# A change to a kernel

A Trainium2 kernel in Tile. Each change is traced through the code before it is run; then its result is given, and at the end why.

## The inputs

From the reference program:

~~~python
D_MODEL = 1024
BATCH = 1
SEQ = 512
DEPTH = 1
FOX_HEADS = 8
FOX_HEAD_DIM = 64
FOX_WIDTH = FOX_HEADS * FOX_HEAD_DIM
DIFF_HEADS = 4
DIFF_QK_DIM = 64
DIFF_V_DIM = 2 * DIFF_QK_DIM
DIFF_WIDTH = DIFF_HEADS * DIFF_V_DIM
BRANCH_WIDTH = 512
N_BRANCHES = 2
BLOCK_Q = 128
ROPE_THETA = 10000.0
NORM_EPS = 1e-6
SUBLN_EPS = 1e-5
SPLIT_SIZES = [
    FOX_WIDTH,
    FOX_WIDTH,
    FOX_WIDTH,
    FOX_HEADS,
    FOX_WIDTH,
    DIFF_HEADS * 2 * DIFF_QK_DIM,
    DIFF_HEADS * 2 * DIFF_QK_DIM,
    DIFF_WIDTH,
    DIFF_WIDTH,
    N_BRANCHES * D_MODEL,
]
N_IN = sum(SPLIT_SIZES)
SPLIT_POINTS = [int(v) for v in np.cumsum(SPLIT_SIZES)[:-1]]
MEM_LEN = 256
A_HEADS = 8
A_HEAD_DIM = 64
A_WIDTH = A_HEADS * A_HEAD_DIM
MOBA_BLOCK = 256
MOBA_TOPK = 3
Q_BLOCK = 128
G_HEADS = 4
G_WIDTH = D_MODEL - A_WIDTH
G_HEAD_V = G_WIDTH // G_HEADS
G_KEY_WIDTH = G_WIDTH // 2
G_HEAD_K = G_KEY_WIDTH // G_HEADS
G_GATE_RANK = 16
G_GATE_NORM = 16.0
G_CHUNK = 64
X_HEADS = 4
def setup_inputs(seed=0):
    out = dict(first_inputs(seed))
    for name, value in second_inputs(seed + 1).items():
        if name != "x":
            out[name + "_2"] = value
    return out
def setup_inputs(seed=0):
    import zlib
    import numpy as np
    out = dict(_drawn_inputs(seed))
    spreads = {}
    factors = {'b_gate_2': 3.925,
     'g_norm_2': 4.151,
     'norm_xattn_2': 8.0,
     'norm_mem_2': 8.0,
     'norm_mlp_2': 6.568}
    for name, (base, spread) in spreads.items():
        noise = np.random.default_rng([zlib.crc32(name.encode()), seed]).standard_normal(out[name].shape)
        drawn = base * np.exp(spread * noise) if base else spread * noise
        out[name] = __import__('jax').numpy.asarray(drawn.astype(out[name].dtype))
    for name, factor in factors.items():
        out[name] = (out[name] * factor).astype(out[name].dtype)
    return out
~~~

## The kernel

This version passes the check below. Parts that the changes do not touch are left out, as marked.

~~~python
import math
from contextlib import ExitStack
import numpy as np
import concourse.bass as bass
import concourse.tile as tile
from concourse import mybir
from concourse._compat import with_exitstack
from concourse.masks import make_identity
F32 = mybir.dt.float32
F32R = mybir.dt.float32r
U8 = mybir.dt.uint8
AF = mybir.ActivationFunctionType
ALU = mybir.AluOpType
PSUM = bass.MemoryType.PSUM
DRAM = bass.MemoryType.DRAM
P = 128
T = 512
D = 1024
NT = T // P
BIG = 1e30
# ... lines 21 to 27 left out
class Weave:
    def __init__(self, tc):
        self.tc, self.nc = tc, tc.nc
        self.now, self.last = 0.0, None
        self.streams = []
    def _chain(self, cost):
        ins = self.nc.cur_bb.bb.instructions[-1]
        if self.last is not None:
            self.tc.add_manual_dep(ins, self.last, mybir.DependencyInfo(
                mybir.DependencyClass.NoSync, mybir.DependencyReason.DATA), reason="order")
        self.last = ins.name
        self.now += cost
    def mm(self, o, lhsT, rhs, start, stop):
        self.nc.tensor.matmul(o, lhsT, rhs, start=start, stop=stop)
        n, m = o.free_size(), o.partition_size()
        if rhs.dtype == F32R:
            self._chain(max(n * 0.4219, 107 if m > 64 else 53))
        else:
            self._chain(4 * max(n * 0.4219, 53))
# ... lines 47 to 53 left out
    def add(self, gen, first=False):
        item = [gen, 0.0, None]
        self.streams.insert(0, item) if first else self.streams.append(item)
    def run(self):
        while self.streams:
            soonest = None
            for item in list(self.streams):
                gen, at, ev = item
                if ev is not None:
                    if ev.at is None:
# ... lines 64 to 72 left out
                soonest = at if soonest is None else min(soonest, at)
            else:
                assert soonest is not None, "streams wait for each other"
                assert self.now < 4e6
                IDLE.append((self.now, soonest - self.now))
                self.now = soonest
@with_exitstack
def two_block_kernel(ctx: ExitStack, tc: tile.TileContext, a: dict, out: bass.AP):
# ... lines 81 to 86 left out
    const = ctx.enter_context(tc.tile_pool(name="const", bufs=1))
    wts = ctx.enter_context(tc.tile_pool(name="wts", bufs=4))
    big = ctx.enter_context(tc.tile_pool(name="big", bufs=1))
    small = ctx.enter_context(tc.tile_pool(name="small", bufs=8))
    dram = ctx.enter_context(tc.tile_pool(name="dram", bufs=1, space=DRAM))
# ... lines 92 to 101 left out
    ident = const.tile([P, P], F32, name="ident")
    make_identity(nc, ident)
    ones = const.tile([P, P], F32R, name="ones")
# ... lines 105 to 114 stand in the diff
    def done(name, after=0.0):
        ev(name).at = pe.now + after
    def split(h, l, src, scale=None):
        hf = h.bitcast(F32)
        if scale is None:
            nc.scalar.copy(h, src)
            nc.vector.tensor_tensor(l, src, hf, op=ALU.subtract)
        else:
            nc.scalar.activation(h, src, AF.Copy, scale=scale)
            nc.vector.scalar_tensor_tensor(l, src, scale, hf, op0=ALU.mult, op1=ALU.subtract)
    def pair(pool, shape, tag, bufs=1):
        h = pool.tile(shape, F32R, tag=tag + "_h", name=tag + "_h", bufs=bufs)
        l = pool.tile(shape, F32R, tag=tag + "_l", name=tag + "_l", bufs=bufs)
        return h, l
# ... lines 129 to 136 left out
    def fetch(pool, src, bufs):
        c = src.shape[1]
        raw = pool.tile([P, src.shape[0] // P * c], F32, tag="raw", name="raw", bufs=bufs)
        nc.sync.dma_start(raw.rearrange("p (k c) -> p k c", c=c), src.rearrange("(k p) c -> p k c", p=P))
        return raw
    def load_w(src):
        k, c = src.shape[0] // P, src.shape[1]
        raw = early.pop(0) if early else fetch(wts, src, 2)
        wh = wts.tile([P, k * c], F32R, tag="wh", name="wh")
        wl = wts.tile([P, k * c], F32R, tag="wl", name="wl")
        split(wh, wl, raw)
        loaded.append(tuple(z.rearrange("p (k c) -> p k c", c=c) for z in (wh, wl)))
# ... lines 149 to 151 left out
    def next_w(extra=AHEAD):
        ahead(1 + extra)
        return loaded.pop(0)
    class ProjT:
        def __init__(self, srcT, src, evac, need=(), name=None, lat=None, n=T):
            self.srcT, self.evac, self.need, self.name, self.lat, self.n = srcT, evac, need, name, lat or LATP, n
            self.kts = src.shape[0] // P
            cw = 1024 // self.kts
            self.blocks = [src[:, c:c + cw] for c in range(0, src.shape[1], cw)]
            self.cw = cw
            queue.extend(self.blocks)
        def part(self, acc, w, c, lo, hi):
            (xh, xl), (wh, wl) = self.srcT, w
            for k in range(self.kts):
                pe.mm3(acc[:, lo:hi], wh[:, k, c], wl[:, k, c], xh[:, k, lo:hi], xl[:, k, lo:hi],
                       k == 0, k == self.kts - 1)
                yield 0
        def run(self):
            for e in self.need:
                yield ev(e)
            m = 0
            for _ in self.blocks:
                w = next_w()
                for j in range(self.cw // P):
                    acc = bank()
                    yield from self.part(acc, w, slice(j * P, j * P + P), 0, self.n)
                    self.evac(m, acc[:, :self.n])
                    put(acc)
                    if self.name:
                        done(self.name if len(self.blocks) * self.cw == P else f"{self.name}{m}", self.lat)
                    m += 1
# ... lines 183 to 203 left out
        def __init__(self, srcT, src, evac, need=(), tiles=None, name=None, nt=NT, depth=2, cut=0, knead=None,
                     kts=None, lat=2500.0):
# ... lines 206 to 262 left out
        nc.scalar.activation(junk, src, AF.Square, scale=1.0 / 32, accum_out=ss)
        return ss
    def plus_eps(ss):
        nc.gpsimd.tensor_scalar(ss, ss, 1e-6, None, op0=ALU.add)
        return ss
    def rstd_of(parts):
# ... lines 269 to 271 left out
        else:
            nc.gpsimd.tensor_tensor(ms, ms, parts[0], op=ALU.add)
# ... lines 274 to 276 left out
    def gain(pool, ap, bufs=2):
        g = pool.tile([P, D], F32, tag="gain", name="gain", bufs=bufs)
        nc.scalar.dma_start(g, ap.to_broadcast([P, D]))
        return g
    def norm_t(pool, src, g, dst, t, name, lat, gap=1700.0, parts=None, hot=True):
        xn = pool.tile([P, D], F32, tag="xn", name="xn", bufs=2)
        urgent = tc.high_priority if hot else ExitStack
        with urgent():
            rs = rstd_of(parts or [sumsq(src, xn)])
            for c in (slice(0, 512), slice(512, D)):
                nc.vector.scalar_tensor_tensor(xn[:, c], src[:, c], rs, g[:, c], op0=ALU.mult, op1=ALU.mult)
        yield lat
        for k0 in range(0, 8, 4):
            tp = bank()
            s = slice(t * P, t * P + P)
            with urgent():
                for k in range(4):
                    pe.transpose(tp[:, k * P:k * P + P], xn[:, (k0 + k) * P:(k0 + k + 1) * P], ident)
                split(dst[0][:, k0:k0 + 4, s], dst[1][:, k0:k0 + 4, s], tp.rearrange("p (k s) -> p k s", s=P))
# ... lines 296 to 298 left out
    class Att:
        def __init__(self, pool, wk_bufs, p_bufs, zg_bufs):
            self.pool, self.wk_bufs, self.p_bufs, self.zg_bufs = pool, wk_bufs, p_bufs, zg_bufs
            self.ptt = pair(pool, [P, 2560], "pt")
            self.free = [0, 1]
        def pts(self, j, i, nj=1, step=1, istep=0, w=P):
            return [bass.AP(z.tensor, z.offset + 384 * j + P * i, [list(z.ap[0]), [384 * step + P * istep, nj], [1, w]])
                    for z in self.ptt]
        def row(self, j, b):
            o = 2048 - 384 * j if b else 512 * j
# ... lines 309 to 316 stand in the diff
            th = self.wk("th")
            nc.scalar.activation(th, z, AF.Tanh, scale=0.5)
            zg = self.pool.tile([P, T], F32, tag="zg", name="zg", bufs=self.zg_bufs)
            nc.vector.scalar_tensor_tensor(zg, th, 1.0, z, op0=ALU.add, op1=ALU.mult)
            return zg
        def probs(self, s, n, window):
            p = self.pool.tile([P, T], F32, tag="p", name="p", bufs=self.p_bufs)
            m = small.tile([P, 1], F32, tag="m", name="m")
            nc.vector.tensor_tensor_reduce(out=p[:, :n], in0=s[:, :n], in1=window, scale=1.0, scalar=HUGE,
                                           op0=ALU.add, op1=ALU.min, accum_out=m)
            put(s)
            sm = small.tile([P, 1], F32, tag="sm", name="sm")
            nc.scalar.activation(p[:, :n], p[:, :n], AF.Exp, bias=m, scale=-1.0, accum_out=sm)
            r = small.tile([P, 1], F32, tag="r", name="r")
            nc.vector.reciprocal(r, sm)
            return p, r
        def transposed(self, p, i, b):
# ... lines 334 to 338 left out
                pts = [bass.AP(z.tensor, z.offset + 2048 - 384 * i, [list(z.ap[0]), [512, i + 1], [1, P]])
                       for z in self.ptt]
            else:
# ... lines 342 to 356 stand in the diff
            av = bank()
            vv = [z.rearrange("p (h c) -> p h c", c=P)[:, h, :] for z in v]
            for j in range(NT):
                c = slice(j * P, T)
                ph, pl = self.row(j, b)
                if j == 0:
                    pe.mm(av, vv[0], ph, True, False)
                pe.mm(av[:64, c], vv[j][:, :64], pl, False, False)
                if j > 0:
                    pe.mm(av[:, c], vv[j], ph, False, j == NT - 1)
            self.free.append(b)
            lo = self.wk("lo")
            nc.scalar.copy(lo[:64, :], av[64:, :])
            nc.vector.tensor_tensor(u[part, :], av[:64, :], lo[:64, :], op=ALU.add)
            put(av)
        def values128(self, v, h, b):
            av = bank()
            for j in range(NT):
                c = slice(j * P, T)
                e = slice(h * P, h * P + P)
                pe.mm3(av[:, c], v[0][:, j, e], v[1][:, j, e], *self.row(j, b), j == 0, j == NT - 1)
            self.free.append(b)
# ... lines 379 to 382 left out
        def log_sigmoid(self, zs, shape):
            nas = [self.wk("na")[:shape[0], :shape[1]] for _ in zs]
            for z, na in zip(zs, nas):
# ... lines 386 to 389 left out
            for z, na in zip(zs, nas):
                nc.vector.scalar_tensor_tensor(z, z, 0.0, na, op0=ALU.min, op1=ALU.subtract)
        def head_norms(self, os, gsc, zgs, dst, k0, eps, name):
            lns = []
            for o in os:
                sq = self.wk("sq")
                nc.scalar.activation(sq, o, AF.Square)
                sh, sl = self.wk("sqh", F32R), self.wk("sql", F32R)
                split(sh, sl, sq)
                yield 6500.0
                ms = bank()
                pe.mm(ms, ones, sh, True, False)
                pe.mm(ms, ones, sl, False, True)
                ln = self.wk("ln")
                nc.scalar.activation(ln, ms, AF.Ln, bias=eps)
                put(ms)
                lns.append(ln)
            for h, (o, ln, zg) in enumerate(zip(os, lns, zgs)):
                nc.scalar.activation(ln, ln, AF.Exp, scale=-0.5)
                nc.vector.scalar_tensor_tensor(o, o, gsc, ln, op0=ALU.mult, op1=ALU.mult)
# ... lines 410 to 421 stand in the diff
        def finish():
            o, at, b, _ = out
            yield max(0.0, at - pe.now)
            for e in o.get("vneed", ()):
                yield ev(e)
            yield from o["out"](b) or ()
        for i, u in enumerate(units):
            while nxt < len(units) and nxt <= i + ahead_of:
                w = units[nxt]
                if nxt > i and any(ev(e).at is None or ev(e).at > pe.now for e in w["need"]):
                    break
                for e in w["need"]:
                    yield ev(e)
                with tc.high_priority():
                    pend.append((w["scores"](), pe.now + lat1(w)))
                nxt += 1
                yield 0
            if out is not None and (i - out[3] > behind or "out" in u):
                yield from finish()
                out = None
                yield 0
            st, at = pend.pop(0)
            yield max(0.0, at - pe.now)
            if b is None:
                while not [z for z in free if z or "keep0" not in u or ev(u["keep0"]).at]:
                    yield 300.0
                b = max(free) if "keep0" in u else free[0]
                free.remove(b)
            with tc.high_priority():
                u["turn"](st, b)
            if "out" in u:
                out, b = (u, pe.now + LATO, b, i), None
            yield 0
        yield from finish()
    def v64_evac(v):
        def f(t, acc):
            vv = v[t].rearrange("p (h c) -> p h c", c=P)
            split(vv[:, :, :64], vv[:, :, 64:], acc.rearrange("p (h c) -> p h c", c=64))
        return f
# ... lines 461 to 466 stand in the diff
    def cols(base, t, n=1):
        return w_in[:, base + P * t:base + P * (t + n)]
    def cols2(base, t, n=1):
        return w_in2[:, base + P * t:base + P * (t + n)]
# ... lines 471 to 477 left out
    with tc.tile_pool(name="n1", bufs=2) as n1:
        xts = []
        vb = ProjN(hT, w_in[:, 3080:3592], v128_evac(v3), tiles=[f"h1_{t}" for t in range(NT)], name="vb", depth=4)
        for t in range(NT):
            xt = n1.tile([P, D], F32, tag="xt", name="xt", bufs=4)
            nc.sync.dma_start(xt, x_in[t * P:t * P + P, :])
            xts.append(xt)
            if t == 0:
                g = gain(n1, a["g_pre"])
            early.append(fetch(n1, queue[t], NT))
# ... lines 488 to 493 left out
        def first_norms():
            for t in range(NT):
                yield from norm_t(n1, xts[t], g, hT, t, "h1_", lat=6000.0 if t == 0 else 1000.0, gap=1200.0)
        pe.add(first_norms())
        pe.add(stream([vb]))
        pe.run()
# ... lines 500 to 518 stand in the diff
                pe.mm3(fs[:8, :], wfh[:, k, :], wfl[:, k, :], hT[0][:, k, :], hT[1][:, k, :], k == 0, k == 7)
                yield 0
            cs = att.wk("cs")[:8, :]
            nc.vector.tensor_scalar(cs, fs[:8, :], bf, None, op0=ALU.add)
            put(fs)
            att.log_sigmoid([cs], (8, T))
            one8 = att.wk("one8")[:8, :]
# ... lines 526 to 536 stand in the diff
            lt = att.wk(nm)[:, :64]
            nc.scalar.dma_start(lt, a[nm].to_broadcast([P, 64]))
            lv.append(lt)
        les = []
        for i in range(2):
            ld = a1.tile([P, 1], F32, name=f"ld{i}")
# ... lines 543 to 545 left out
            les.append(ld)
        lam = a1.tile([P, 1], F32, name="lam")
        nc.vector.tensor_tensor(lam, les[0], les[1], op=ALU.subtract)
        lam_init = 0.8 - 0.6 * math.exp(-0.3 * 0)
        nc.vector.tensor_scalar(lam, lam, lam_init, None, op0=ALU.add)
        gs = a1.tile([P, 1], F32, name="gs")
        nc.scalar.dma_start(gs, a["g_subln"].rearrange("o e -> e o"))
# ... lines 553 to 559 stand in the diff
                for b in range(4):
                    nc.sync.dma_start(sw[32 * b:32 * b + 32], raw[32 * (b ^ 1):32 * (b ^ 1) + 32])
# ... lines 562 to 570 stand in the diff
            nc.scalar.dma_start(tab, a["rp_table_2"])
            th, tl = pair(a1, [32, 8], "tabs")
            split(th, tl, tab)
            yield ev("dk0")
            for c, n in ((slice(0, 512), 2), (slice(512, NWIN), 8)):
                w = c.stop - c.start
                raw = att.wk("hot")[:32, :w]
                nc.scalar.dma_start(raw, a["c_hot"][:, c])
                hot = att.wk("hotr", F32R)[:32, :w]
                nc.scalar.copy(hot, raw)
# ... lines 581 to 584 left out
                pe.mm(s[:8, :w], th, hot, True, False)
                pe.mm(s[:8, :w], tl, hot, False, True)
                nc.vector.tensor_tensor(far, s[:8, :w], far, op=ALU.add)
                put(s)
                for h in range(0, 8, n):
                    nc.gpsimd.dma_start(rows[h:h + n, :, c], far[h:h + n].unsqueeze(1).to_broadcast([n, P, w]))
            done("rows")
# ... lines 592 to 605 stand in the diff
        def g_evac(b, m0):
            def f(n, acc):
                t = tgp.tile([P, T], F32, tag="tg", name="tg", bufs=TG)
                nc.scalar.activation(t, acc, AF.Tanh, scale=0.5)
                th[b, m0 + n] = t
            return f
        mT = []
        def b_evac(b, m0):
            def f(n, acc):
                t = th[b, m0 + n]
                nc.vector.scalar_tensor_tensor(t, t, 1.0, acc, op0=ALU.add, op1=ALU.mult)
                if b == 0:
                    nc.gpsimd.tensor_tensor(t, t, th[1, m0 + n], op=ALU.add)
                    split(mT[0][:, m0 + n, :], mT[1][:, m0 + n, :], t, 0.5)
            return f
        def gates(c, b):
            return [ProjT(hT, cols(4104 + 1024 * b, 2 * c, 2), g_evac(b, 2 * c))]
        def branch(b, c, need=()):
            return [ProjT(sub(mixT, 4 * b, 4), w_branch[b][:, 256 * c:256 * c + 256], b_evac(b, 2 * c), need,
                          name=f"br{b}{c}_")]
        jobs = diff_qk(0) + diff_qk(1) + diff_z(0) + diff_z(1)
# ... lines 627 to 641 stand in the diff
                if h % 2 == 0:
                    us[t] = att.o()
                att.values64(v4, h, us[t], b)
                if h % 2:
                    z = us[t]
                    nc.vector.tensor_tensor(z, z, zgs[t], op=ALU.mult)
# ... lines 648 to 654 stand in the diff
            u = {"need": [f"dq{h}", f"dk{h}"], "n": 128 * (i + 1) + 300}
# ... lines 656 to 662 stand in the diff
                (p1, r1), (p2, r2) = pr
                nc.vector.tensor_scalar(p2[:, :n], p2[:, :n], r2, lam, op0=ALU.mult, op1=ALU.mult)
                nc.vector.scalar_tensor_tensor(p1[:, :n], p1[:, :n], r1, p2[:, :n], op0=ALU.mult, op1=ALU.subtract)
                return p1
            def out(b):
                os.append(att.values128(v3, h, b))
                done(f"diff{h}")
                if h % 2:
                    pe.add(att.head_norms(os[h - 1:h + 1], gs, dz[h - 1:h + 1], mixT, 3 + h, eps5, f"dn{h // 2}"), True)
            u["scores"], u["turn"] = scores, lambda p, b: att.transposed(p, i, b)
            if i == NT - 1:
                u["out"], u["vneed"] = out, ["vb", f"dz{h}"] + ([f"dn{h // 2 - 1}"] if h > 1 else [])
# ... lines 675 to 681 stand in the diff
        mT += pair(m1, [P, 8, T], "mT")
        gp = gain(m1, a["g_post"])
        gn = gain(m1, a["norm_mix_2"])
        ys = [m1.tile([P, D], F32, tag="y", name="y", bufs=4) for _ in range(NT)]
        xts, yss = {}, {}
        def y_norm(t, y):
            rs, ss = rstd_of(yss[t]), []
            junk = m1.tile([P, D], F32, tag="xn", name="junk", bufs=2)
            for c in (slice(0, 512), slice(512, D)):
                nc.vector.scalar_tensor_tensor(y[:, c], y[:, c], rs, xts[t][:, c], op0=ALU.mult, op1=ALU.add)
                ss.append(sumsq(y[:, c], junk[:, c]))
            plus_eps(ss[0])
            yield from norm_t(m1, y, gn, hT, t, "h2_", H2LAT, H2GAP, ss)
        def y_evac(c):
            def f(t, acc):
                s = slice(512 * c, 512 * c + 512)
                ss = sumsq(acc, ys[t][:, s])
                nc.vector.tensor_tensor(ys[t][:, s], acc, gp[:, s], op=ALU.mult)
                yss.setdefault(t, []).append(ss if c else plus_eps(ss))
                if c == 1:
                    xts[t] = m1.tile([P, D], F32, tag="xt", name="xt", bufs=1)
                    nc.scalar.dma_start(xts[t], x_in[t * P:t * P + P, :])
                    pe.add(y_norm(t, ys[t]), True)
# ... lines 705 to 708 left out
        for c in range(2):
            jobs.append(ProjN(mT, w_out[:, 512 * c:512 * c + 512], y_evac(c), knead={3: "br03_1"}, depth=4 * c))
        def gqk(t):
            return [ProjT(hT, cols2(1536, t), None, name=f"qg{t}"), ProjT(hT, cols2(1792, t), None, name=f"kg{t}")]
        gqks = gqk(0) + gqk(1)
        h2 = [f"h2_{t}" for t in range(NT)]
        late = LateT(gqks[:LATE2], h2[:2], h2[2:], 2 * P)
        pe.add(stream(jobs + [Do(late.first)]))
        pe.run()
        for t in range(NT):
            nc.sync.dma_start(x1[t * P:t * P + P, :], ys[t])
    tgs.close()
    with tc.tile_pool(name="a2", bufs=1) as a2:
        att = Att(a2, 6, 3, 2)
        gn2 = a2.tile([P, 1], F32, name="gn2")
        nc.gpsimd.dma_start(gn2, a["g_norm_2"].rearrange("o e -> e o"))
        nc.vector.tensor_scalar(gn2, gn2, 0.5, None, op0=ALU.mult)
        eps6 = a2.tile([P, 1], F32, name="eps6")
        nc.vector.memset(eps6, 1e-6)
        msk = a2.tile([P, 8, P], U8, name="msk")
        for i in range(2):
            mraw = att.wk("mraw")
            nc.gpsimd.dma_start(mraw, a["c_lvl"][:, 512 * i:512 * i + 512])
# ... lines 732 to 742 stand in the diff
        qg, kg, bc, tots, tot2s, zgs = [], [], [], [], [], []
        def decays():
            keep = att.wk("keep")
# ... lines 746 to 749 left out
            for k in range(8):
                pe.mm3(gl[:16, :], wgh[:, k, :], wgl[:, k, :], hT[0][:, k, :], hT[1][:, k, :], k == 0, k == 7)
                yield 0
            glh, gll = att.wk("glh", F32R)[:16, :], att.wk("gll", F32R)[:16, :]
            split(glh, gll, gl[:16, :])
# ... lines 755 to 757 left out
            for t in range(2):
                s = bank()
                c = slice(t * P, t * P + P)
                pe.mm3(s, wuh[:, c], wul[:, c], glh, gll, True, True)
                z = att.wk("za")
                nc.vector.tensor_scalar(z, s, bg[:, t:t + 1], None, op0=ALU.add)
                put(s)
                zs.append(z)
                yield 0
            att.log_sigmoid(zs, (P, T))
            for t in range(2):
                b = a2.tile([P, T], F32, name=f"bc{t}")
                nc.vector.tensor_tensor_scan(b, keep, zs[t], 0.0, op0=ALU.mult, op1=ALU.add)
                bc.append(b)
                tot = a2.tile([P, NT + 1], F32, name=f"tot{t}")
                nc.vector.tensor_scalar(tot[:, :NT], b.rearrange("p (b c) -> p b c", c=P)[:, :, P - 1], 1.0 / 16, None, op0=ALU.mult)
                tot2 = tot[:, NT:]
                nc.vector.tensor_tensor(tot2, tot[:, 0:1], tot[:, 1:2], op=ALU.add)
# ... lines 776 to 784 stand in the diff
        ats = []
        def blocks(x, y, h, l):
            s = bank()
            part = slice(64 * (h % 2), 64 * (h % 2) + 64)
            for b in range(NT):
                c = slice(b * P, b * P + P)
                pe.mm(s[:, c], x[part, c], y[part, c], True, True)
            nc.vector.copy_predicated(ats[h], msk[:, l:l + 1, :].to_broadcast([P, NT, P]),
                                      s.rearrange("p (b c) -> p b c", c=P))
            put(s)
        def level(t, w):
            q, k, b = qg[t], kg[t], bc[t]
            dd = att.wk("dd")
            b3, d3 = [z.rearrange("p (m s) -> p m s", s=2 * w) for z in (b, dd)]
            q4, k4, d4 = [z.rearrange("p (m u s) -> p m u s", u=2, s=w) for z in (q, k, dd)]
            nc.vector.tensor_tensor(d3, b3, b3[:, :, w - 1:w].to_broadcast([P, T // (2 * w), 2 * w]), op=ALU.subtract)
            nc.scalar.activation(d4[:, :, 1, :], d4[:, :, 1, :], AF.Exp, scale=1.0 / 16)
            nc.scalar.activation(d4[:, :, 0, :], d4[:, :, 0, :], AF.Exp, scale=-1.0 / 16)
# ... lines 803 to 805 left out
        def gla_scores():
            for t in range(2):
                for h in (2 * t, 2 * t + 1):
                    at = a2.tile([P, NT, P], F32, tag="at", name="at", bufs=4)
                    nc.gpsimd.memset(at, 0.0)
                    ats.append(at)
            todo = [(t, l, w) for t in range(2) for l, w in [(7, 0)] + list(enumerate(LEVELS))]
            pend = []
            for i, (t, l, w) in enumerate(todo):
                for e in (f"qg{t}", f"kg{t}", f"b{t}"):
                    yield ev(e)
                while len(pend) < 2 and i + len(pend) < len(todo) and todo[i + len(pend)][0] == t:
                    _, l2, w2 = todo[i + len(pend)]
                    pend.append(level(t, w2) if w2 else (None, 0.0))
                dd, at = pend.pop(0)
                yield max(0.0, at - pe.now)
                for h in (2 * t, 2 * t + 1):
                    blocks(dd if w else kg[t], dd if w else qg[t], h, l)
# ... lines 824 to 845 left out
        def gla_out():
# ... lines 847 to 849 left out
            for h in range(4):
# ... lines 851 to 853 left out
                while 0 not in att.free:
                    yield 300.0
                att.free.remove(0)
                part = slice(64 * (h % 2), 64 * (h % 2) + 64)
                s1, s2 = bank(), bank()
                for i in (0, 2):
                    pe.mm(s1[:, i * P:i * P + P], e1[part, i * P:i * P + P], e1[part, (i + 1) * P:(i + 2) * P], True, True)
                for i in range(2):
                    pe.mm(s2[:, i * 256:i * 256 + 256], e2[part, i * P:i * P + P], e2[part, 2 * P:], True, True)
                split(*att.pts(0, 0, NT, 1, 1), ats[h])
                split(*att.pts(0, 1, 2, 2, 2), s1.rearrange("p (b u c) -> p b u c", u=2, c=P)[:, :, 0, :])
                split(*att.pts(0, 2, 2, 1, 0, 256), s2.rearrange("p (b c) -> p b c", c=256))
# ... lines 866 to 869 left out
                os.append(att.values128(v3, h, 0))
# ... lines 871 to 875 left out
        qs, ks = [], []
        def moba_unit(h, i, us={}, wns={}):
            t = h // 2
            u = {"need": [f"mq{t}", f"mk{t}"] + ["rows"] * (h + i == 0), "n": 128 * (i + 1)}
            part = slice(64 * (h % 2), 64 * (h % 2) + 64)
            def scores():
                if i == 0:
                    for g in ([0, 1] if h == 0 else [h + 1] if h < 7 else []):
# ... lines 884 to 890 stand in the diff
                nc.vector.tensor_scalar(p[:, :n], p[:, :n], r, None, op0=ALU.mult)
                return p
            def out(b):
                if h % 2 == 0:
                    us[t] = att.o("mo", 1)
                att.values64(v4, h, us[t], b)
                if h % 2:
                    split(mixT[0][:, t, :], mixT[1][:, t, :], us[t])
                    done(f"moba{t}")
                    done(f"mo{t}", 2500.0)
            u["scores"], u["turn"] = scores, lambda p, b: att.transposed(p, i, b)
            if i == 0:
                u["keep0"] = "go3"
            if i == NT - 1:
                u["out"], u["vneed"] = out, ["mva"] + ["go3"] * (h == 1)
# ... lines 906 to 915 stand in the diff
        jobs += [ProjN(hT, w_in2[:, 1024:1536], v64_evac(v4), name="mva")]
        jobs += rg(1) + mq(2) + mq(3)
        out2 = [ProjN(mixT, w_out2[:, 512 * c:512 * c + 512], None, cut=0 if c else 3, depth=4 * c, kts=[4, 6, 0, 2],
                      need=["gn0", "gn1"]) for c in range(2)]
        out2[0].knead = {2: "mo1", 3: "mo3"}
        jobs.append(Do(out2[0].first))
        pe.add(attention(att.free, [moba_unit(h, i) for h in range(8) for i in range(NT)], 2, 1))
        pe.add(gla_out())
        pe.add(gla_scores())
        pe.add(stream(jobs))
        pe.run()
    vps.close()
    xres = ctx.enter_context(tc.tile_pool(name="xres", bufs=1)).tile([P, NT, D], F32, name="xres")
    nc.gpsimd.dma_start(xres, x1.rearrange("(t p) d -> p t d", p=P))
    def add_res(pool, g, name, lat, gap, hot=True):
        parts = {}
        def evac(c):
            def f(t, acc):
                y = xres[:, t, 512 * c:512 * c + 512]
                with tc.high_priority():
                    nc.vector.tensor_tensor(y, acc, y, op=ALU.add)
                    ss = sumsq(y, acc)
                    parts.setdefault(t, []).append(ss if c else plus_eps(ss))
                if c == 1:
                    pe.add(norm_t(pool, xres[:, t, :], g, hT, t, name, lat, gap, parts[t], hot), True)
            return f
        return evac
    with ExitStack() as xa:
        x2 = xa.enter_context(tc.tile_pool(name="x2", bufs=1))
        kx = pair(x2, [P, 8, 256], "kx")
        vx = pair(x2, [P, 2, D], "vx")
        with tc.tile_pool(name="x2n", bufs=1) as x2n:
            memT = pair(x2n, [P, 8, 256], "memT")
# ... lines 949 to 956 left out
                def f(t, acc):
                    s = slice(512 * c, 512 * c + 512)
                    split(vx[0][:, t, s], vx[1][:, t, s], acc)
# ... lines 960 to 972 left out
        free = [0, 1]
        def q_evac(h):
            def f(n, acc):
                if n == 0:
                    qx[h] = pair(x2, [P, 2, T], "qx", bufs=2)
                split(qx[h][0][:, n, :], qx[h][1][:, n, :], acc, 1.0 / 16)
            return f
        def cross_unit(h, i):
            u = {"need": [f"qx{h}_1"] + [f"h3_{t}" for t in range(4)], "n": 256}
            qi = slice(i * P, i * P + P)
            def scores():
                q = qx[h]
                s = bank()
                for d in range(2):
                    pe.mm3(s[:, :256], q[0][:, d, qi], q[1][:, d, qi], kx[0][:, 2 * h + d, :], kx[1][:, 2 * h + d, :],
                           d == 0, d == 1)
                if i == NT - 1:
                    done(f"cxs{h}")
                m = small.tile([P, 1], F32, tag="m", name="m")
                nc.vector.tensor_reduce(m, s[:, :256], axis=mybir.AxisListType.X, op=ALU.max, negate=True)
                p = x2.tile([P, 256], F32, tag="px", name="px", bufs=3)
                sm = small.tile([P, 1], F32, tag="sm", name="sm")
                nc.scalar.activation(p, s[:, :256], AF.Exp, bias=m, accum_out=sm)
                put(s)
                r = small.tile([P, 1], F32, tag="r", name="r")
                nc.vector.reciprocal(r, sm)
                nc.vector.tensor_scalar(p, p, r, None, op0=ALU.mult)
                return p
# ... lines 1001 to 1033 left out
        pe.add(attention(free, [cross_unit(h, i) for h in range(4) for i in range(NT)], 2, 1))
        def u_evac(m):
            def f(n, acc):
                r = relu[m % 2]
                nc.scalar.activation(r, acc, AF.Relu)
                nc.vector.tensor_tensor(r, acc, r, op=ALU.mult)
                split(uT[0][:, m, :], uT[1][:, m, :], r)
# ... lines 1041 to 1049 left out
    with tc.tile_pool(name="f2", bufs=1) as f2:
# ... lines 1051 to 1055 left out
            def f(t, acc):
                y = xres[:, t, 512 * c:512 * c + 512]
                nc.vector.tensor_tensor(y, acc, y, op=ALU.add)
                if s == 0:
                    return
                ss = sumsq(y, acc)
                fin.setdefault(t, []).append(ss if c else plus_eps(ss))
                if c == 1:
                    rs = rstd_of(fin[t])
                    for q in range(2):
                        e = slice(512 * q, 512 * q + 512)
                        o = f2.tile([P, T], F32, tag="o", name="o", bufs=3)
                        nc.vector.scalar_tensor_tensor(o, xres[:, t, e], rs, gf[:, e], op0=ALU.mult, op1=ALU.mult)
                        (nc.scalar if q else nc.sync).dma_start(out[0, t * P:t * P + P, e], o)
# ... lines 1070 to 1078 left out
def _constants():
# ... lines 1080 to 1091 left out
    sel = np.zeros((P, 8), np.float32)
    for h in range(8):
        sel[h, h] = sel[32 + h, h] = 1.0
# ... lines 1095 to 1116 left out
~~~

## The check

Each version is built for the chip and then run in the instruction-level simulator with its race detector on. The run must end, and the outputs must be finite and agree with the reference within bounds. A version can fail by a data race, a semaphore race, a deadlock, NaN or inf, wrong values, a read of memory that it has not written, or a refusal by the build. The simulator fills memory that was never written with NaN and refuses most reads of bytes that still belong to an earlier tile. Tile gives a tile its slot at its first write; tiles of one tag take their slots in the order in which the code first writes them, while other ready work may be reordered; a deadlock over slots is found when the kernel is built. The race detector takes semaphore waits and drains, with what follows from them, as order. Queue order serves between TensorE's matmuls and transposes, except in the row-tile case below; on another engine it does not order a compute instruction's write after an earlier compute instruction's read, whatever the distance. It also counts as data races, when nothing orders them, two engines on one PSUM bank and 32-partition quadrant, reads included; two matmuls from different row tiles of one tiling mode into one bank and quadrant; and two Pool instructions in which different Q7 cores both read or both write the same 16 partitions, the cores being counted from each operand's start partition. A wait on an engine's compute instruction covers its earlier compute instructions. Most reads of SBUF or PSUM bytes last written under another tensor's name are refused, padding included.

## Change 1, to the kernel above

~~~diff
--- before.py
+++ after.py
@@ -105,10 +105,6 @@
     nc.vector.memset(ones.bitcast(F32), 1.0 / P)
     mhalf = const.tile([P, 1], F32, name="mhalf")
     nc.vector.memset(mhalf, -0.5)
-    win = const.tile([P, T], F32, name="win")
-    nc.gpsimd.memset(win, 0.0)
-    nc.gpsimd.affine_select(win, win, pattern=[[-1, T]], compare_op=ALU.is_ge, fill=BIG,
-                            base=T - P, channel_multiplier=1)
     events = {}
     def ev(name):
         return events.setdefault(name, Event())
@@ -309,8 +305,21 @@
             return [z[:, o:o + T - P * j] for z in self.ptt]
         def wk(self, name="wk", dtype=F32):
             return self.pool.tile([P, T], dtype, tag="wk", name=name, bufs=self.wk_bufs)
-        def qk(self, tag, dtype=F32R):
-            return self.pool.tile([P, T], dtype, tag=tag, name=tag, bufs=2)
+        def two(self, tag, dtype=F32R):
+            return self.pool.tile([P, 2, T], dtype, tag=tag, name=tag, bufs=2)
+        def stack_q(self, src, scale):
+            q = self.two("q2")
+            for c in range(2):
+                own, other = slice(64 * c, 64 * c + 64), slice(64 - 64 * c, 128 - 64 * c)
+                split(q[own, c, :], q[other, c, :], src[own, :], scale)
+            return q
+        def stack_k(self, src):
+            k, l = self.two("k2"), self.pool.tile([P, T], F32R, tag="kl", name="kl", bufs=2)
+            for c in range(2):
+                own, other = slice(64 * c, 64 * c + 64), slice(64 - 64 * c, 128 - 64 * c)
+                split(k[own, c, :], l[own, :], src[own, :])
+                nc.gpsimd.tensor_copy(k[other, c, :], k[own, c, :])
+            return k, l
         def o(self, tag="o", bufs=2):
             return self.pool.tile([P, T], F32, tag=tag, name=tag, bufs=bufs)
         def gate(self, z):
@@ -342,15 +351,12 @@
                 pts = self.pts(0, i, i + 1)
             split(*pts, tp[:, :(i + 1) * P].rearrange("p (j s) -> p j s", s=P))
             put(tp)
-        def scores(self, q, k, part, i, extra=None):
+        def scores(self, q, k, c, i):
             n = (i + 1) * P
             s = bank()
-            qs = slice(i * P, i * P + P)
-            if extra is not None:
-                pe.mm(s[:, :n], extra[0], extra[1][:, :n], True, False)
-            pe.mm(s[:, :n], q[0][part, qs], k[0][part, :n], extra is None, False)
-            pe.mm(s[:, :n], q[0][part, qs], k[1][part, :n], False, False)
-            pe.mm(s[:, :n], q[1][part, qs], k[0][part, :n], False, True)
+            qs, own = slice(i * P, i * P + P), slice(64 * c, 64 * c + 64)
+            pe.mm(s[:, :n], q[:, c, qs], k[0][:, c, :n], True, False)
+            pe.mm(s[:, :n], q[own, c, qs], k[1][own, :n], False, True)
             return s, n
         def values64(self, v, h, u, b):
             part = slice(64 * (h % 2), 64 * (h % 2) + 64)
@@ -410,12 +416,10 @@
                 nc.vector.tensor_tensor(o, o, zg, op=ALU.mult)
                 split(dst[0][:, k0 + h, :], dst[1][:, k0 + h, :], o)
             done(name, 7000.0)
-        def qk_evac(self, store, tag, scale):
-            def f(n, acc):
-                t = (self.qk(tag + "_h"), self.qk(tag + "_l"))
-                split(t[0], t[1], acc, scale)
-                store.append(t)
-            return f
+        def q_evac(self, store, scale):
+            return lambda n, acc: store.append(self.stack_q(acc, scale))
+        def k_evac(self, store):
+            return lambda n, acc: store.append(self.stack_k(acc))
     def attention(free, units, ahead_of, behind):
         lat1 = lambda u: LAT1 + 4.0 * u["n"]
         pend, nxt, out, b = [], 0, None, None
@@ -461,6 +465,7 @@
     def v128_evac(v):
         return lambda t, acc: split(v[0][:, t, :], v[1][:, t, :], acc)
     rows = dram.tile([8, P, NWIN], F32, name="rows")
+    crow = dram.tile([8, T], F32, name="crow")
     x1 = dram.tile([T, D], F32, name="x1")
     hT = pair(big, [P, 8, T], "hT")
     mixT = pair(big, [P, 8, T], "mixT")
@@ -500,19 +505,17 @@
     vt = vpool.tile([P, NT, 1024], F32R, tag="v", name="v")
     v4 = [vt[:, t, :] for t in range(NT)]
     with tc.tile_pool(name="a1", bufs=1) as a1:
-        att = Att(a1, 4, 4, 4)
+        att = Att(a1, 3, 4, 4)
+        win = a1.tile([P, T], F32, name="win")
+        nc.gpsimd.memset(win, 0.0)
+        nc.gpsimd.affine_select(win, win, pattern=[[-1, T]], compare_op=ALU.is_ge, fill=BIG,
+                                base=T - P, channel_multiplier=1)
         wf = a1.tile([P, 8, 8], F32, name="wf")
         nc.scalar.dma_start(wf, w_in[:, 1536:1544].rearrange("(k p) c -> p k c", p=P))
         wfh, wfl = pair(a1, [P, 8, 8], "wfs")
         split(wfh, wfl, wf)
         bf = a1.tile([8, 1], F32, name="bf")
         nc.scalar.dma_start(bf, a["b_forget"].rearrange("o h -> h o"))
-        selr = a1.tile([P, 8], F32, name="selr")
-        nc.scalar.dma_start(selr, a["c_sel"])
-        sel = a1.tile([P, 8], F32R, name="sel")
-        nc.vector.tensor_copy(sel, selr)
-        crow = a1.tile([P, T], F32R, name="crow")
-        nc.vector.memset(crow.bitcast(F32), 0.0)
         def forget():
             fs = bank()
             for k in range(8):
@@ -526,11 +529,11 @@
             nc.vector.memset(one8, 1.0)
             c8 = att.wk("c8")[:8, :]
             nc.vector.tensor_tensor_scan(c8, one8, cs, 0.0, op0=ALU.mult, op1=ALU.add)
-            split(crow[0:8], crow[32:40], c8)
+            nc.gpsimd.dma_start(crow, c8)
             done("crow", 9000.0)
-        rc = a1.tile([P, T], F32, name="rc")
+        rc = a1.tile([P, T], F32, tag="wn", name="rc", bufs=2)
         nc.scalar.dma_start(rc, a["c_cos"])
-        rsn = a1.tile([P, T], F32, name="rsn")
+        rsn = a1.tile([P, T], F32, tag="wn", name="rsn", bufs=2)
         nc.scalar.dma_start(rsn, a["c_sin"])
         lv = []
         for nm in ("lambda_q1", "lambda_k1", "lambda_q2", "lambda_k2"):
@@ -553,7 +556,7 @@
         nc.vector.tensor_scalar(gs, gs, 0.5 * (1.0 - lam_init), None, op0=ALU.mult)
         eps5 = a1.tile([P, 1], F32, name="eps5")
         nc.vector.memset(eps5, 1e-5)
-        def rope_evac(store, tag, scale):
+        def rope_evac(store, scale=None):
             def f(n, acc):
                 raw, sw = att.wk("raw"), att.wk("sw")
                 nc.scalar.copy(raw, acc)
@@ -562,9 +565,7 @@
                 nc.vector.tensor_tensor(raw, raw, rc, op=ALU.mult)
                 nc.gpsimd.tensor_tensor(sw, sw, rsn, op=ALU.mult)
                 nc.vector.tensor_tensor(raw, raw, sw, op=ALU.add)
-                t = (att.qk(tag + "_h"), att.qk(tag + "_l"))
-                split(t[0], t[1], raw, scale)
-                store.append(t)
+                store.append(att.stack_q(raw, scale) if scale else att.stack_k(raw))
             return f
         def bias_rows():
             tab = a1.tile([32, 8], F32, name="tab")
@@ -592,14 +593,14 @@
         qs, ks, zgs, dq, dk, dz = [], [], [], [], [], []
         def fox_qk(t):
             need = [f"foxs{t - 2}"] if t > 1 else [f"diffs{t + 2}"]
-            return [ProjT(hT, cols(0, t), att.qk_evac(qs, "q", -0.125), need, f"q{t}"),
-                    ProjT(hT, cols(512, t), att.qk_evac(ks, "k", None), need, f"k{t}")]
+            return [ProjT(hT, cols(0, t), att.q_evac(qs, -0.125), need, f"q{t}"),
+                    ProjT(hT, cols(512, t), att.k_evac(ks), need, f"k{t}")]
         def fox_z(t):
             return [ProjT(hT, cols(1544, t), lambda n, acc: zgs.append(att.gate(acc)), [f"dn{t // 2}"], name=f"z{t}")]
         def diff_qk(h):
             need = [f"diffs{h - 2}"] if h > 1 else []
-            return [ProjT(hT, cols(2056, h), rope_evac(dq, "q", -0.125), need, f"dq{h}", 12000.0),
-                    ProjT(hT, cols(2568, h), rope_evac(dk, "k", None), need, f"dk{h}", 12000.0)]
+            return [ProjT(hT, cols(2056, h), rope_evac(dq, -0.125), need, f"dq{h}", 12000.0),
+                    ProjT(hT, cols(2568, h), rope_evac(dk), need, f"dk{h}", 12000.0)]
         def diff_z(h):
             return [ProjT(hT, cols(3592, h), lambda n, acc: dz.append(att.gate(acc)), name=f"dz{h}")]
         th = {}
@@ -627,15 +628,20 @@
         jobs += [ProjN(hT, w_in[:, 1024:1536], v64_evac(v4), name="va")] + diff_qk(2) + [Do(forget)] + diff_z(2) + diff_z(3)
         jobs += diff_qk(3) + gates(0, 1) + fox_qk(0) + fox_z(0) + fox_z(1) + fox_qk(1) + fox_z(2) + fox_z(3)
         jobs += branch(1, 0, ["dn1"]) + fox_qk(2) + gates(1, 1) + fox_qk(3) + branch(1, 1) + gates(0, 0)
-        def fox_unit(h, i, us={}):
+        def fox_unit(h, i, us={}, wns={}):
             t = h // 2
             u = {"need": [f"q{t}", f"k{t}", "crow"], "n": 128 * (i + 1), "keep0": "diff3"}
-            part = slice(64 * (h % 2), 64 * (h % 2) + 64)
+            last = slice(i * P, i * P + P)
             def scores():
-                s, n = att.scores(qs[t], ks[t], part, i, (sel[:, h:h + 1].to_broadcast([P, P]), crow))
-                if h % 2 and i == NT - 1:
+                if i == NT - 1:
+                    for g in ([0, 1] if h == 0 else [h + 1] if h < 7 else []):
+                        wns[g] = a1.tile([P, T], F32, tag="wn", name="wn", bufs=2)
+                        nc.gpsimd.dma_start(wns[g], crow[g:g + 1, :].to_broadcast([P, T]))
+                s, n = att.scores(qs[t], ks[t], h % 2, i)
+                if h % 2 and i == 0:
                     done(f"foxs{t}")
-                p, r = att.probs(s, n, win[:, T - n:])
+                nc.gpsimd.tensor_tensor(wns[h][:, last], wns[h][:, last], win[:, T - P:], op=ALU.add)
+                p, r = att.probs(s, n, wns[h][:, :n])
                 nc.vector.tensor_scalar(p[:, :n], p[:, :n], r, None, op0=ALU.mult)
                 return p
             def out(b):
@@ -648,7 +654,7 @@
                     split(mixT[0][:, t, :], mixT[1][:, t, :], z, 0.5)
                     done(f"fox{t}")
             u["scores"], u["turn"] = scores, lambda p, b: att.transposed(p, i, b)
-            if i == NT - 1:
+            if i == 0:
                 u["out"], u["vneed"] = out, ["va"] + ["diff3", f"z{t}"] * (h % 2)
             return u
         def diff_unit(h, i, os=[]):
@@ -656,7 +662,7 @@
             def scores():
                 pr = []
                 for b in range(2):
-                    s, n = att.scores(dq[h], dk[h], slice(64 * b, 64 * b + 64), i)
+                    s, n = att.scores(dq[h], dk[h], b, i)
                     pr.append(att.probs(s, n, win[:, T - n:]))
                 if i == NT - 1:
                     done(f"diffs{h}")
@@ -675,7 +681,7 @@
             return u
         pe.add(bias_rows())
         pe.add(attention(att.free, [diff_unit(h, i) for h in range(4) for i in range(NT)], 1, 1))
-        pe.add(attention(att.free, [fox_unit(h, i) for h in range(8) for i in range(NT)], 2, 1))
+        pe.add(attention(att.free, [fox_unit(h, i) for h in range(8) for i in reversed(range(NT))], 2, 1))
         pe.add(stream(jobs))
         pe.run()
     with tc.tile_pool(name="m1", bufs=1) as m1:
@@ -732,11 +738,13 @@
             nc.vector.tensor_copy(msk[:, 4 * i:4 * i + 4, :], mraw.rearrange("p (l c) -> p l c", c=P))
         wg = att.wk("wg")[:, :P].rearrange("p (k c) -> p k c", c=16)
         nc.gpsimd.dma_start(wg, w_in2[:, 2560:2576].rearrange("(k p) c -> p k c", p=P))
-        wgh, wgl = pair(a2, [P, 8, 16], "wgs")
+        ws = a2.tile([P, 2, 8, 16], F32R, tag="wn", name="wgs", bufs=2)
+        wgh, wgl = ws[:, 0], ws[:, 1]
         split(wgh, wgl, wg)
         wu = att.wk("wu")[:16, :256]
         nc.gpsimd.dma_start(wu, a["w_gate_up_2"][0])
-        wuh, wul = att.wk("wuh", F32R)[:16, :256], att.wk("wul", F32R)[:16, :256]
+        ws = a2.tile([P, 2, 256], F32R, tag="wn", name="wus", bufs=2)
+        wuh, wul = ws[:16, 0], ws[:16, 1]
         split(wuh, wul, wu)
         bg = a2.tile([P, 2], F32, name="bg")
         nc.gpsimd.dma_start(bg, a["b_gate_2"][0].rearrange("(t p) -> p t", p=P))
@@ -776,9 +784,12 @@
                 tots.append(tot)
                 tot2s.append(tot2)
                 done(f"b{t}", 12000.0)
-        def gl_evac(store, tag, scale):
+        both = {}
+        def gl_evac(store, tag, t, scale):
             def f(n, acc):
-                z = att.qk(tag, F32)
+                if t == 0:
+                    both[tag] = att.two(tag, F32)
+                z = both[tag][:, t, :]
                 nc.scalar.activation(z, acc, AF.Copy, scale=scale)
                 store.append(z)
             return f
@@ -884,7 +895,7 @@
                         wns[g] = a2.tile([P, T], F32, tag="wn", name="wn", bufs=2)
                         nc.gpsimd.dma_start(wns[g], bass.AP(rows.tensor, rows.offset + g * P * NWIN + 127,
                                                             [[NWIN - 1, P], [1, T]]))
-                s, n = att.scores(qs[t], ks[t], part, i)
+                s, n = att.scores(qs[t], ks[t], h % 2, i)
                 if h % 2 and i == NT - 1:
                     done(f"mobas{t}")
                 p, r = att.probs(s, n, wns[h][:, T - n:])
@@ -906,10 +917,11 @@
             return u
         def mq(t):
             need = ["gla1"] if t == 1 else [f"mobas{t - 2}"] if t > 1 else []
-            return [ProjT(hT, cols2(0, t), att.qk_evac(qs, "q", -0.125), need, f"mq{t}"),
-                    ProjT(hT, cols2(512, t), att.qk_evac(ks, "k", None), need, f"mk{t}")]
-        for j, store, tag, scale in zip(gqks, (qg, kg) * 2, ("q_h", "q_l", "k_h", "k_l"), (0.125, 1.0) * 2):
-            j.evac = gl_evac(store, tag, scale)
+            return [ProjT(hT, cols2(0, t), att.q_evac(qs, -0.125), need, f"mq{t}"),
+                    ProjT(hT, cols2(512, t), att.k_evac(ks), need, f"mk{t}")]
+        for t in range(2):
+            gqks[2 * t].evac = gl_evac(qg, "q2", t, 0.125)
+            gqks[2 * t + 1].evac = gl_evac(kg, "k2", t, 1.0)
         def rg(t):
             return [ProjT(hT, cols2(2576, 2 * t, 2), lambda n, acc: zgs.append(att.gate(acc)), ["gn0"] * t, name=f"rg{t}_")]
         jobs = [Do(late.rest)] + gqks[LATE2:] + [Do(decays), ProjN(hT, w_in2[:, 2048:2560], v128_evac(v3), name="vg")] + mq(0) + rg(0) + mq(1)
~~~

### Trace

1. The hunks in order.
- `win` leaves `const` and reappears in pool `a1`.
- `qk` becomes `two` ([P,2,T], bufs 2), with `stack_q` (tag q2) and `stack_k` (tags k2, kl), including a Pool copy across partition halves.
- `scores` goes from three or four matmuls to two.
- `q_evac`/`k_evac` replace `qk_evac`.
- DRAM `crow` [8,T] is new. `wk_bufs` in a1 falls from 4 to 3, and `selr`, `sel` and SBUF `crow` are gone.
- `rc`/`rsn` move to tag wn. `rope_evac` stacks.
- Fox units run i = 3..0 with `wns` rows and a Pool add.
- In a2 the wgs/wus weights use tag wn, the GLA q/k use planes of q2/k2, and `mq` uses the new evacs.

2. Is the score algebra right? For c=0, `split(q[own, c, :], q[other, c, :], src[own, :], scale)` puts qh in rows 0-63 and ql in rows 64-127. `stack_k` puts kh in rows 0-63, its copy in 64-127, and kl in `l[0:64]`. The K=128 matmul gives qh·kh + ql·kh, and the K=64 matmul adds qh·kl. For c=1 the halves swap and `own` is 64-127. The flags are True,False then False,True on one bank. Both matmuls write all 128 output partitions over the same n columns, so the `has_written` bits left by the first make the second add. One matmul is a full-height tile and the other a 64-row tile, so they are not two row tiles of one mode.

3. Are the split operands legal? Vector writes `q[64:128,0]` from PSUM rows 0-63 and SBUF rows 0-63. There is one PSUM input, the starts are 0 and 64, and the output dtype is 4-byte in SBUF. In the rope case both SBUF inputs start at the same partition, so the Trainium skill's different-quadrant hang does not arise. On the accumulator bank, ScalarE reads rows 64-127 for c=1 and VectorE reads rows 0-63 for c=0. Those are different quadrants. Within one half, `l` depends on `hf`.

4. Do three wk slots deadlock? The four lambda tiles: the fourth needs lq1 or lk1 released. Their reduction needs only those two and may be scheduled earlier. Its lines are left out, but four simultaneous tiles plus a wk scratch tile would already have stuck with four slots. `head_norms`: sq0, sqh0 and sql0 take the three slots, and ln0 takes sq0's. sq1 and sqh1 take the two freed after the `ms` matmuls, and sql1 needs ln0's. ln0's readers are the Exp and `scalar_tensor_tensor(o, o, gsc, ln)` of h=0. Neither depends on sql1 or ln1, so they are ready work that can move ahead. `forget`: cs, na, one8, then c8 on na's slot. Rope holds raw and sw. No cycle appears.

5. Fox window. `win[p,j]` is 0 for j ≤ 384+p, else BIG, so `win[:, T-P:]` masks j' > p. At h=0, i=3 the code loads rows 0 and 1, adds the mask to columns 384:512 and reads n=512. At i=2 it masks 256:384 and reads n=384, so the BIG block is no longer read. At i=0 it masks 0:128 and reads 128. Descending order is what makes the in-place add valid. The row adds C_j to the negated score, as sel×crow did.

6. Slots of wn: rc and rsn are last used by dk3's rope, which the stream emits before `fox_qk(0)`. wns[2] is created at h=1, i=3, after h=0, i=0 was emitted. `done(f"foxs{t}")` moves to i=0, the last scores of the odd head, and `out` moves to i=0 too. The pt regions for b=0 and b=1 stay disjoint and are written per i, so reversal does not change what `values64` reads. The `crow` write and its broadcasts go through one DRAM tile that Tile tracks.

7. a2: wgs needs 1 KiB and wus 2 KiB in 2 KiB slots. `Do(decays)` precedes `mq(0)` and so the first moba wns. GLA q0,q1 share one q2 tile and k0,k1 one k2 tile. mq(0) takes the other slot, and mq(1) waits for "gla1", whose `done` is in left-out lines. gqks order is q0,k0,q1,k1, which matches `gqks[2 * t]`.

8. Space per partition: q/k tags go from 16 to 20 KiB, wk falls 2, SBUF crow falls 2, and win moves. Phase a1 is about level with before. Phase a2 gains about 1 KiB. The total cannot be formed from the printed lines.

9. The Pool copy: `nc.gpsimd.tensor_copy(k[other, c, :], k[own, c, :])`. By the check's count from each operand's start, c=0 has cores 0-3 reading partitions 0-63 and writing 64-127. For c=1, cores 0-3 read 64-127 and write 0-63. Between the two copies, reads meet different partitions and so do writes. Is a full-width Pool instruction close by? `nc.gpsimd.tensor_tensor(sw, sw, rsn, op=ALU.mult)` has cores 4-7 reading and writing 64-127. That meets c=0's writes and c=1's reads from different cores.

10. Is that pair ordered? Within dk0's evac it is: Pool mult → Vector add → Scalar split → Pool copy. Forward to dq1's evac: its mult waits for the sw DMA. That DMA waits for dq1's raw, copied by ScalarE from PE output, and for a wk slot. None of these waits for dk0's Pool copy, which is itself a consumer of the split. k2's copied half is read only by PE for `scores`, and dq1's projection matmuls need no such score (`need` is [] for h=1). The Trainium skill says Pool queue order does not hold the Q7 cores to each other. The bytes differ, so Tile's byte tracking draws no data dependency between them.

11. Does it recur? The fox Pool add on `wns[h][:, last]` has data waits on its row DMA and earlier Vector readers, again not necessarily on the newest `stack_k` copy. The visible full-width Pool operations of the passing code start at partition 0, so core k always met its own 16 partitions. These copies are the first printed Pool operands that start at 64.

12. Weighing: the arithmetic, windows, tags and slots hold on the printed lines. The remaining exposure is the half-swapping Pool copy beside full-width Pool work with no semaphore found between them in this trace. If the detector does ask for shared bytes, nothing else found here fails. The forecast is a data race, first near dk0's copies and the next rope's Pool multiply.

Verdict before the run: it fails with a data race (chance of passing: 42 in 100).

### Result

The version passed the check.

## Why change 1 passed

A near version was refused by the build:

~~~text
ValueError: Not enough space for pool "a2" with 84.15625 kb per partition, max_allocated=0 in MemoryType.SB. There was 83.4375 kb per partition left
  Pool allocated at kernel.py:727
  line 1124, in kernel: two_block_kernel(tc, aps, out)
~~~

From that version to this one:

~~~diff
--- before.py
+++ after.py
@@ -106,8 +106,4 @@
     mhalf = const.tile([P, 1], F32, name="mhalf")
     nc.vector.memset(mhalf, -0.5)
-    win = const.tile([P, T], F32, name="win")
-    nc.gpsimd.memset(win, 0.0)
-    nc.gpsimd.affine_select(win, win, pattern=[[-1, T]], compare_op=ALU.is_ge, fill=BIG,
-                            base=T - P, channel_multiplier=1)
     events = {}
     def ev(name):
@@ -511,4 +507,8 @@
     with tc.tile_pool(name="a1", bufs=1) as a1:
         att = Att(a1, 3, 4, 4)
+        win = a1.tile([P, T], F32, name="win")
+        nc.gpsimd.memset(win, 0.0)
+        nc.gpsimd.affine_select(win, win, pattern=[[-1, T]], compare_op=ALU.is_ge, fill=BIG,
+                                base=T - P, channel_multiplier=1)
         wf = a1.tile([P, 8, 8], F32, name="wf")
         nc.scalar.dma_start(wf, w_in[:, 1536:1544].rearrange("(k p) c -> p k c", p=P))
@@ -726,5 +726,5 @@
     tgs.close()
     with tc.tile_pool(name="a2", bufs=1) as a2:
-        att = Att(a2, 6, 2, 2)
+        att = Att(a2, 6, 3, 2)
         gn2 = a2.tile([P, 1], F32, name="gn2")
         nc.gpsimd.dma_start(gn2, a["g_norm_2"].rearrange("o e -> e o"))
@@ -739,9 +739,11 @@
         wg = att.wk("wg")[:, :P].rearrange("p (k c) -> p k c", c=16)
         nc.gpsimd.dma_start(wg, w_in2[:, 2560:2576].rearrange("(k p) c -> p k c", p=P))
-        wgh, wgl = pair(a2, [P, 8, 16], "wgs")
+        ws = a2.tile([P, 2, 8, 16], F32R, tag="wn", name="wgs", bufs=2)
+        wgh, wgl = ws[:, 0], ws[:, 1]
         split(wgh, wgl, wg)
         wu = att.wk("wu")[:16, :256]
         nc.gpsimd.dma_start(wu, a["w_gate_up_2"][0])
-        wuh, wul = att.wk("wuh", F32R)[:16, :256], att.wk("wul", F32R)[:16, :256]
+        ws = a2.tile([P, 2, 256], F32R, tag="wn", name="wus", bufs=2)
+        wuh, wul = ws[:16, 0], ws[:16, 1]
         split(wuh, wul, wu)
         bg = a2.tile([P, 2], F32, name="bg")
~~~

The place where the near version failed is the SBUF space of `a2`; the margins of the other pools are not printed. Merging `q_h`, `q_l`, `k_h`, `k_l` (8 slots of 2 KiB, 16 KiB) into `q2`, `k2` and `kl` (8 + 8 + 4 = 20 KiB) adds 4 KiB.

The message gives the near version's sum: 84.15625 KiB wanted, 83.4375 KiB left. Three of the differences change that sum:
- `win` ([P, 512] F32, 2 KiB) leaves `const`, which stays open, for `a1`, which closes before `a2` opens. That leaves 85.4375 KiB.
- `ws = a2.tile([P, 2, 8, 16], F32R, tag="wn", name="wgs", bufs=2)` puts the 1 KiB pair into an existing 2 KiB `wn` slot.
- `Att(a2, 6, 3, 2)` adds one 2 KiB `p` slot.

The `wus` move changes nothing, since its tiles sat in `wk` slots. The pool now needs 84.15625 - 1 + 2 = 85.15625 KiB and fits with 0.28125 KiB (288 bytes) over. With three `p` slots, undoing either saving alone would overflow (by arithmetic, not run). The deciding rule, that open pools must fit together in a partition, comes from the message.

The values also hold: `stack_q` and `stack_k` give qh·kh + ql·kh in one K=128 matmul and qh·kl in the second. Descending `i` never rereads a masked block of `wns[h]`.

The trace in hindsight. Steps 9 to 12 went wrong as a forecast. They took `nc.gpsimd.tensor_copy(k[other, c, :], k[own, c, :])` beside `nc.gpsimd.tensor_tensor(sw, sw, rsn, op=ALU.mult)` as an unordered pair. The core count is right, and the printed chain shows no wait from the later multiply to `dk0`'s copies. The run reported no race, though. Whether an order left untraced exists, or the detector did not count this pair, no message tells. Steps 10 and 11 inferred missing order from data dependencies alone, without showing the waits that the build emits. The pass settles nothing about the chip for that pair.

Step 8 had the right net growth, 4 - 1 - 2 = 1 KiB for the `a2` phase, and then left space as open. The printed shapes show both compensations, the scope of `win` and the `wn` slot for `wgs`, but that step tied neither to whether the pool fits. The absolute margin becomes visible only with the message.

Steps 2, 4, 5, 6 and 7 stand.

To carry over. When a change widens tiles in one phase pool, net the bytes for every phase, counting constants moved out of long-lived pools and small tiles folded into existing tag slots.
